# A change to a kernel

A Trainium2 kernel in raw Bass. Each change is traced through the code before it is run; then its result is given, and at the end why.

## The inputs

From the reference program:

~~~python
D_MODEL = 1024
BATCH = 1
SEQ = 256
DEPTH = 2
N_META = 16
BLOCK = 128
MLA_HEADS = 4
Q_LORA = 256
KV_LORA = 256
QK_NOPE = 128
QK_ROPE = 64
QK_HEAD = QK_NOPE + QK_ROPE
V_HEAD = 128
MLA_WIDTH = MLA_HEADS * V_HEAD
RET_HEADS = 4
RET_HEAD = 128
RET_WIDTH = RET_HEADS * RET_HEAD
MIX_WIDTH = MLA_WIDTH + RET_WIDTH
IN_SIZES = (Q_LORA, KV_LORA, QK_ROPE, RET_WIDTH, RET_WIDTH, RET_WIDTH, RET_WIDTH)
N_IN = sum(IN_SIZES)
D_FF = -(-(8 * D_MODEL) // (3 * 256)) * 256
ROPE_BASE = 10000.0
EPS = 1e-6
NEG_INF = -1e30
GRID_W = 64
CTX_LEN = 256
N_MIXERS = 3
N_POOL_LAYERS = len(range(0, DEPTH, N_MIXERS))
N_DIFF_LAYERS = len(range(1, DEPTH, N_MIXERS))
N_NAT_LAYERS = len(range(2, DEPTH, N_MIXERS))
D_FF_2 = ((8 * D_MODEL // 3 + 255) // 256) * 256
N_MOD = 9
POOL_WINDOWS = (2, 4, 8, 16)
POOL_GROUPS = len(POOL_WINDOWS)
POOL_GW = D_MODEL // POOL_GROUPS
DIFF_HEADS = 8
DIFF_HD = D_MODEL // DIFF_HEADS // 2
NAT_HEADS = 16
NAT_HD = D_MODEL // NAT_HEADS
def setup_inputs(seed=0):
    out = dict(first_inputs(seed))
    for name, value in second_inputs(seed + 1).items():
        if name != "x":
            out[name + "_2"] = value
    return out
def setup_inputs(seed=0):
    import zlib
    import numpy as np
    out = dict(_drawn_inputs(seed))
    spreads = {}
    factors = {'q_a_norm_g': 4.433,
     'q_norm_g': 4.878,
     'k_norm_g': 4.316,
     'mla_out_norm_g': 3.22,
     'ret_norm_g': 5.916,
     'ret_norm_b': 5.604,
     'ffn_norm_g': 3.307,
     'ada_b_2': 6.915,
     'pool_scale_2': 23.113,
     'diff_lam_2': 6.103,
     'diff_subln_g_2': 200.0,
     'ctx_2': 3.047,
     'norm_g_2': 4.728,
     'ffn_w_in_2': 2.729,
     'ffn_w_out_2': 2.731}
    for name, (base, spread) in spreads.items():
        noise = np.random.default_rng([zlib.crc32(name.encode()), seed]).standard_normal(out[name].shape)
        drawn = base * np.exp(spread * noise) if base else spread * noise
        out[name] = __import__('jax').numpy.asarray(drawn.astype(out[name].dtype))
    for name, factor in factors.items():
        out[name] = (out[name] * factor).astype(out[name].dtype)
    return out
~~~

## The kernel

This version passes the check below. Parts that the changes do not touch are left out, as marked.

~~~python
from contextlib import ExitStack
import numpy as np
import concourse.bass as bass
from concourse import mybir
F32 = mybir.dt.float32
F32R = mybir.dt.float32r
ALU = mybir.AluOpType
ACT = mybir.ActivationFunctionType
AX = mybir.AxisListType
P = 128
D = 1024
KT = D // P
DEPTH = 2
N_META, SEQ, CTX = 16, 256, 256
T1 = N_META + SEQ
T2 = SEQ + CTX
TALL = N_META + T2
HEADS = 4
LORA_T = 2
ROPE = 64
QK_HEAD = 192
FF_T = 22
FF_A, FF_B = 12, 10
N_MOD = 9
MOD_T = N_MOD * KT
DHEADS = 8
# ... lines 27 to 37 left out
S_LAT, S_RQ, S_RK, S_RV, S_MIX, S_OUT, S_FFN1 = 0, 2, 4, 6, 8, 14, 18
MIX_TILES = (16, 16, 12, 8, 8, 8)
# ... lines 40 to 46 left out
S_QKV = S_F4 + FFN_SLOTS
S_WO = S_QKV + 12
# ... lines 49 to 55 stand in the diff
C_BAND = C_DEC + HEADS * T1
C_EPS = C_BAND + 8 * BAND
NC_ = C_EPS + 2
M_NORM, M_LAT, M_Q, M_K, M_RET, M_MLA, NCOL = 0, 16, 22, 34, 46, 58, 70
def constant_tables():
    t = np.zeros((P, NC_), np.float32)
    t[:, C_ID:C_ID + P] = np.eye(P)
# ... lines 63 to 85 stand in the diff
    n = np.arange(SEQ)
    axis = np.where((i % DHD < DHD // 2)[:, None], (n // GRID_W)[None, :], (n % GRID_W)[None, :])
    rope(C_CD, C_SD, axis, DHD // 2, i % 16)
    for h in range(HEADS):
        g = np.log(1.0 - 2.0 ** (-5.0 - h))
        diff = np.arange(T1)[None, :] - i[:, None]
# ... lines 92 to 102 left out
def build(nc, dram, out):
    ctx = ExitStack()
    with ctx:
        def sb(name, shape, dt=F32, where=ctx, align=32):
            return where.enter_context(nc.sbuf_tensor(name, shape, dt, align_bytes=align))
        def sem(name):
            return ctx.enter_context(nc.semaphore(name))
# ... lines 110 to 116 left out
        sqb = sb("sqb", [P, 4, T2])
        tn = sb("tn", [P, 2, T2])
# ... lines 119 to 123 left out
        tab = sb("tab", [P, NC_])
# ... lines 125 to 140 left out
        with ExitStack() as mix1:
            lat = sb("lat", [P, 4, T1], F32, mix1)
            zq = sb("zq", [P, HEADS, T1], F32, mix1)
            zk = sb("zk", [P, HEADS, T1], F32, mix1)
            zv = sb("zv", [P, HEADS, T1], F32, mix1)
            sgz = sb("sgz", [P, HEADS, T1], F32, mix1)
            kpe = sb("kpe", [P, T1], F32, mix1)
            krp = sb("krp", [P, HEADS, T1], F32, mix1)
            qf = sb("qf", [P, 6, T1], F32, mix1)
# ... lines 150 to 152 left out
            ret_p = sb("ret_p", [P, 2, RET_COLS], F32, mix1)
            ksq = sb("ksq", [P, 4, T1], F32, mix1)
# ... lines 155 to 161 stand in the diff
                ret_flat[:, 0:HEADS * 144].rearrange("p (h n) -> p h n", n=144), zk]
        ksq_flat, zv_flat, sqb_flat = (x[:, :, :].rearrange("p a n -> p (a n)") for x in (ksq, zv, sqb))
        turned = [[sqb_flat[:, 1024:1088]], [sqb_flat[:, 0:512], sqb_flat[:, 512:1024]],
                  [ksq_flat[:, 0:512], zv_flat[:, 0:512], zv_flat[:, 512:1024]]]
        mo = [qf[:, :, :].rearrange("p a n -> p (a n)")[:, 512 * q:512 * (q + 1)] for q in range(3)]
# ... lines 167 to 169 left out
        with ExitStack() as mix3:
            dq = sb("dq", [P, DHEADS, SEQ], F32, mix3)
            dk = sb("dk", [P, DHEADS, T2], F32, mix3)
            dvn = sb("dvn", [P, 4, D], F32, mix3)
            dp = sb("dp", [P, 2, 2, T2], F32, mix3)
            dat = sb("dat", [P, 2, 4, P], F32, mix3)
            dy = sb("dy", [P, T2], F32, mix3)
            dsm = sb("dsm", [P, 6, 32], F32, mix3)
# ... lines 178 to 184 stand in the diff
        mbt = ctx.enter_context(nc.psum_tensor("mbt", [P, 4, 512], F32))
        mb = [mbt[:, i, :] for i in range(4)]
        tab_in, vec_in, tok_in = sem("tab_in"), sem("vec_in"), [sem("tok_in0"), sem("tok_in1")]
        raw_in = [sem("raw_in0"), sem("raw_in1")]
        hi_ready, lo_ready, slot_done, evac_done = sem("hi_ready"), sem("lo_ready"), sem("slot_done"), sem("evac_done")
# ... lines 190 to 207 left out
        qk_sq, q_col, k_col, q_mean, k_mean, q_rcol, k_rcol, k_row, qr_gain = (sem(n) for n in (
            "qk_sq", "q_col", "k_col", "q_mean", "k_mean", "q_rcol", "k_rcol", "k_row", "qr_gain"))
# ... lines 210 to 213 left out
            "mla_s", "mla_ss", "mla_mean", "mla_rcol", "mla_f", "mla_y", "scale_ready"))
# ... lines 215 to 221 stand in the diff
        std_ready, ret_v = sem("std_ready"), sem("ret_v")
# ... lines 223 to 240 left out
        def col(t, c):
            return t[:, c:c + 1]
        def done_at(s):
            return s + 3
# ... lines 245 to 275 left out
        def ada_phases():
            r, turns = {}, [0, 0]
            for f, (it, per) in ADA.items():
                for ph, ((n, final), p) in enumerate(zip(per, PAIRS)):
                    r[f, ph] = (it, n, final, tuple(turns))
                    for count, times in ((n, p - 1), (final, 1)):
                        it += count * times
                        for t in range(count):
                            turns[t % 2] += times
            assert it == DEPTH * MOD_T
            return r
# ... lines 287 to 294 stand in the diff
        MO = [mb[2], mb[0], mb[3]]
# ... lines 296 to 311 left out
        def wait_evac(e, L, i):
            if i in LAST_TILE:
                e.wait_ge(evac_done, done_at(slot_base(L) + LAST_TILE[i]))
            else:
# ... lines 316 to 327 stand in the diff
        M_O = 16
        def k_slot(p):
            return S_QKV + 4 + 2 * p
        def v_slot(p):
# ... lines 332 to 339 stand in the diff
            return S_QKV + 5 + u // 2
        block = ctx.enter_context(nc.Block())
        @block.sync
        def _(sp):
            for k in range(0, KT, KT // 2):
                sp.dma_start(R[:, k:k + KT // 2, 0:T1], dram["tok"][:, k:k + KT // 2, :]).then_inc(tok_in[k // 4], 16)
            sp.dma_start(vec1[:, :], dram["vec1"]).then_inc(vec_in, 16)
            sp.dma_start(tab[:, 0:C_CM], dram["tab"][:, 0:C_CM]).then_inc(tab_in, 16)
            def load(p, b, src, tiles):
                sp.wait_ge(lo_ready, free_at(2 * p + b))
                sp.dma_start(raw[b][:, 0:tiles, :], src).then_inc(raw_in[b], 16)
# ... lines 351 to 355 left out
            def ffn(p0, f):
                half = [FF_A // 2, KT // 2, FF_B // 2, KT // 2]
# ... lines 358 to 364 left out
            for L in range(DEPTH):
                pl = L * (L1_SLOTS // 2)
                for b in range(2):
                    load(pl, b, dram["win"][L, b], SIDE_T)
                if L == 0:
                    sp.dma_start(tab[:, C_CM:NC_], dram["tab"][:, C_CM:NC_]).then_inc(rest_in, 16)
# ... lines 371 to 373 left out
                if L == 0:
                    sp.dma_start(cond[:, :, :], dram["cond"]).then_inc(cond_in, 16)
                    sp.dma_start(lamv[:, :, :], dram["lam"]).then_inc(cond_in, 16)
                    sp.dma_start(vec2[:, :], dram["vec2"]).then_inc(cond_in, 16)
                    sp.dma_start(R[:, :, T1:TALL], dram["ctx"]).then_inc(ctx_in, 16)
                load(pl + 4, 0, dram["mixa"][L], MIX_TILES[0])
# ... lines 380 to 387 stand in the diff
                ffn(pl + S_FFN1 // 2, L)
            ffn(S_F2 // 2, 2)
            for b in range(2):
                load(S_POOL // 2, b, dram["pool"][b], KT)
# ... lines 392 to 400 left out
            for k in range(0, KT, 2):
                sp.wait_ge(out_ready, k // 2 + 1)
                sp.dma_start(out[:, k:k + 2, :], R[:, k:k + 2, N_META:T1]).then_inc(out_done, 16)
            sp.wait_ge(out_done, 4 * 16)
        @block.gpsimd
        def _(pool):
            nc.gpsimd.memset(mhalf[:, :], -0.5).then_inc(half_ready, 1)
            pool.wait_ge(half_ready, 1)
            def load_ada(f):
                for ph in range(4):
                    it, n, final, _ = PHASES[f, ph]
                    if n == 4 and (f, ph) == (2, 0):
                        pool.wait_ge(ada_used, it + 2)
                    def pair(i, count):
                        for r in range(count):
                            pool.wait_ge(ada_used, it + i * n + r + (2 if n == 1 else 1))
                            nc.gpsimd.dma_start(ada_w[r % 2][:, :], dram["ada"][it + i * n + r]).then_inc(ada_in[r % 2], 16)
# ... lines 418 to 427 left out
                nc.gpsimd.tensor_tensor(rcol[:, c:c + cols], mcol[:, c:c + cols], mhalf[:, 0:cols], ALU.pow).then_inc(done, 1)
# ... lines 429 to 435 stand in the diff
                nc.gpsimd.tensor_tensor(ra[:, k % 2, :], tile, tab[:, cc:cc + n], ALU.mult).then_inc(rot_c, 1)
            def context_sum(ks):
                pool.wait_ge(ctx_in, 16)
                sq = tn[:, :, T2 - P:T2]
                for k in ks:
# ... lines 441 to 449 left out
                    nc.gpsimd.tensor_tensor(total, total, sq, ALU.add).then_inc(cs_sum, 1)
            for L in range(DEPTH):
                base = L * L1_SLOTS
# ... lines 453 to 457 left out
                for k in range(8):
                    s = (S_RQ if k < 4 else S_RK) + (k % 4) // 2
                    rope(L * ROPES1, k, rope1(k), T1, rot_a, lambda e, s=s: e.wait_ge(evac_done, done_at(base + s)))
                rope(L * ROPES1, 8, rope1(8), T1, rot_a, lambda e: e.wait_ge(kpe_ready, L + 1))
                for k in (9, 10):
                    rope(L * ROPES1, k, rope1(k), T1, rot_a, lambda e, k=k: e.wait_ge(qr_gain, L * 2 + k - 8))
# ... lines 464 to 493 left out
            def d_rotations(ks):
                for k in ks:
                    rope(DEPTH * ROPES1, k, rope2(k), SEQ, drot_a, lambda e, k=k: e.wait_ge(evac_done, done_at(rope2_slot(k))))
# ... lines 497 to 508 left out
        def _(pe):
# ... lines 510 to 584 left out
            def gemm_part(b, hi, lo, c, ks, ready, r0, done=False):
                a = slice(c * SEQ, (c + 1) * SEQ)
                for k in ks:
                    pe.wait_ge(ready, r0 + k + 1)
# ... lines 589 to 623 left out
            def gemm_first(p, b, kt, mt, hi, lo, n, ready, r0, order=None, part=(True, True)):
# ... lines 625 to 628 left out
                for i, k in enumerate(order):
                    first, final = part[0] and i == 0, part[1] and i == len(order) - 1
                    pe.wait_ge(ready, r0 + i + 1)
# ... lines 632 to 639 left out
            def gemm(p, b, kt, mt, hi, lo, n, ready=None, r0=0, early=None, thin=None, between=None):
                s = 2 * p + b
                if ready is not None:
                    pe.wait_ge(ready, r0 + kt - 2)
# ... lines 644 to 648 left out
                for m in range(mt):
# ... lines 650 to 654 left out
                    for k in range(kt):
                        if ready is not None and m == 0 and k >= kt - 2:
                            pe.wait_ge(ready, r0 + k + 1)
# ... lines 658 to 668 left out
            def ffn(p0, f, xi, n, after, before=None):
                hi, lo = xn(0, n)
                mh, ml = mid(n)
                for half, (up, cnt) in enumerate(((FF_A // 2, FF_A), (FF_B // 2, FF_B))):
# ... lines 673 to 697 left out
                    with pe.Fori(0, KT // 2 - halved) as i:
                        for b in range(2):
                            gemm(p0 + i, b, cnt, 1, mh, ml, n, mid_ready, f * FF_T + (0 if half == 0 else FF_A))
                    p0 = p0 + KT // 2
                    if halved:
                        for b in range(2):
# ... lines 704 to 715 stand in the diff
                norm(2 * L)
# ... lines 717 to 725 stand in the diff
                            o, z = VT[j][0:tn_, h * P:(h + 1) * P], zv[:, h, t0:t0 + tn_]
                            if r:
                                last = nc.tensor.transpose(o, z, ident)
                            else:
                                last = mm(o, z, tab[:, C_CENTRE:C_CENTRE + P], start=True, stop=True)
                        last.then_inc(vt_ready, 1)
                def tile_gemm(i, j0, kt, hi, lo, ks=None, thin=None):
                    ks = ks or range(kt)
                    s = slot_base(L) + (sum(i > t for t in LAST_TILE))
                    if ks[0] == 0:
                        pe.wait_ge(lo_ready, done_at(s))
                        if i < 2:
                            pe.wait_ge(evac_done, done_at(base + S_RV))
# ... lines 739 to 763 left out
                pe.wait_ge(evac_done, done_at(base + 1))
                gemm(pl + 1, 1, KT, 2, hi, lo, T1, thin=lat_thin)
# ... lines 766 to 774 stand in the diff
                    for m in range(2):
                        tile_gemm(T_KV + 2 * h + m, j0 + m * LORA_T, LORA_T, lambda k: cn_hi[:, LORA_T + k, :],
                                  lambda k: cn_lo[:, LORA_T + k, :])
                def r_scores(h):
                    pe.wait_ge(rope_done, L * ROPES1 + 4 + h + 1)
# ... lines 780 to 787 left out
                def r_pv(h):
# ... lines 789 to 791 left out
                    else:
                        pe.wait_ge(evac_done, done_at(base + S_RV + 1))
# ... lines 794 to 814 left out
                def r_thin(k):
                    for i in range(2 * k - 4, 2 * k - 2) if k >= 2 else ():
                        t0 = TT1[i // HEADS][0]
                        last = mm(RO[0][:, i:i + 1], sqb[:, i % HEADS, t0:t0 + P], ones[:, 0:1], start=True, stop=True)
                        if i == 11:
                            last.then_inc(ret_col, 1)
# ... lines 821 to 834 stand in the diff
                pe.wait_ge(lat_ready, L * 4 + 4)
                kv_gemm(0, 4)
                r_pv(0)
                kv_gemm(1, 8)
# ... lines 839 to 850 stand in the diff
                pe.wait_ge(qk_sq, L * 19 + 19)
# ... lines 852 to 902 left out
                pe.wait_ge(rope_done, L * ROPES1 + 11)
# ... lines 904 to 1044 left out
            ffn(S_F3 // 2, 3, 6, T2, 6, 7)
            ffn(S_F4 // 2, 4, 7, T2, 7, 8)
            hq, lq = xn(0, SEQ)
# ... lines 1048 to 1063 stand in the diff
                    o = gp[0][m][:, 0:T2]
                    j = m * KT + k
# ... lines 1066 to 1085 left out
            def wo_part(j, ms):
                s = S_WO + j
                if ms[0] == 0:
                    pe.wait_ge(lo_ready, done_at(s))
# ... lines 1090 to 1096 stand in the diff
                    if j == 3 and m == 7:
# ... lines 1098 to 1112 left out
            def d_scores(u):
                h, q = DUNITS[u]
                pe.wait_ge(rope_done, r0 + DHEADS + h + 1)
# ... lines 1116 to 1143 left out
                    last = nc.tensor.transpose(mb[2][:, i * P:(i + 1) * P], dy[:, i * P:(i + 1) * P], ident)
                last.then_inc(o_turn, 1)
# ... lines 1146 to 1156 stand in the diff
            v_part(0, 3)
            for u in range(UNITS):
# ... lines 1159 to 1162 left out
                if p < 4:
                    if i < 2:
# ... lines 1165 to 1172 stand in the diff
                if u >= 4 and i == 0:
                    o_turned(u // 4 - 1)
# ... lines 1175 to 1189 left out
        def _(act):
# ... lines 1191 to 1195 left out
            def square(ni, m, s, side):
# ... lines 1197 to 1200 left out
                A(sqb[:, side, 0:n], R[:, m, c0:c0 + n], ACT.Square).then_inc(sq_ready, 1)
            def norm1(ni):
                n = NORMS[ni][1]
                for k in range(KT):
                    act.wait_ge(t_ready, tiled(ni) + k + 1)
                    A(xn_hi[:, k, 0:n], tn[:, k % 2, 0:n], ACT.Copy).then_inc(xh_ready, 1)
            def square_x(ni, m):
                act.wait_ge(res_x, 2 * ended(ni) + m - (KT - 2) + 1)
                act.wait_ge(sq_used, summed(ni) + m + 1)
                A(sqb[:, m % 2, 0:SEQ], R[:, m, N_META:T1], ACT.Square).then_inc(xq_ready, 1)
            def square_ctx(ni, m, s):
                act.wait_ge(evac_done, done_at(s))
                act.wait_ge(sq_used, summed(ni) + m + 1)
                A(sqb[:, m % 2, SEQ:T2], R[:, m, T1:TALL], ACT.Square).then_inc(sq_ready, 1)
# ... lines 1215 to 1236 left out
            def out_slots(s0, ni, tiles, halves=False):
# ... lines 1238 to 1241 left out
                for g in range(4):
# ... lines 1243 to 1247 left out
                    if g == 3:
                        act.wait_ge(slot_done, done_at(s0 + 3))
                        late_high(4)
                        late_high(5)
                    act.wait_ge(evac_done, done_at(s0 + g))
# ... lines 1253 to 1259 left out
            def ffn(p0, n, nxt, ni, late=None):
                for half, (up, cnt) in enumerate(((FF_A // 2, FF_A), (FF_B // 2, FF_B))):
                    j0 = (late or 0) * FF_T + (0 if half == 0 else FF_A)
                    def silu(p, j, b):
                        if late is None:
                            act.wait_ge(slot_done, done_at(2 * p + b))
                            A(sg[:, b, 0:n], gp[b][0][:, 0:n], ACT.Silu).then_inc(sg_ready, 1)
# ... lines 1267 to 1315 left out
                    for b in range(2):
# ... lines 1317 to 1320 left out
                        if half == 1 and b == 0:
                            square(ni, KT - 2, 2 * p0 - 2, b)
            def layer1(L):
                base = L * L1_SLOTS
                pl = L * (L1_SLOTS // 2)
                def nxt(s):
# ... lines 1327 to 1332 stand in the diff
                    ops = [(d, gp[b][m][:, 0:T1], func) for m, d in enumerate(dst)]
                    if square is not None:
                        ops += [(d, gp[b][m][:, 0:T1], ACT.Square) for m, d in enumerate(square)]
# ... lines 1336 to 1350 left out
                def ret_out(h):
                    act.wait_ge(rpv_done, L * HEADS + h + 1)
                    A(zq[:, h, :], RO[h % 2][:, 0:T1], ACT.Copy).then_inc(ro_ready, 1)
                def ret_square(h):
                    act.wait_ge(k_col, L + 1)
                    act.wait_ge(ro_ready, L * HEADS + h + 1)
                    A(sqb[:, h, 0:T1], zq[:, h, :], ACT.Square).then_inc(osq_ready, 1)
                norm1(2 * L)
                for j in range(2):
                    copies(S_LAT + j, [lat[:, 2 * j, :], lat[:, 2 * j + 1, :]], square=[qsq[:, 2 * j, :], qsq[:, 2 * j + 1, :]])
# ... lines 1361 to 1366 stand in the diff
                            A(cn_hi[:, i, :], lat[:, i, :], ACT.Copy).then_inc(lat_h, 1)
                tile(T_KPE, kpe[:, :])
                v_evac(0)
                for m in range(4):
                    tile(T_Q + m, qf[:, m, :])
# ... lines 1372 to 1421 left out
                for h in range(HEADS):
                    act.wait_ge(y_f, L * HEADS + h + 1)
                    A(xn_hi[:, HEADS + h, 0:T1], zq[:, h, :], ACT.Copy).then_inc(y_h, 1)
# ... lines 1425 to 1466 left out
            def pool_squares(c, ks):
                for k in ks:
# ... lines 1469 to 1477 left out
                    A(sqb[:, k % 4, 0:SEQ], r, ACT.Square).then_inc(pool_sq, 1)
# ... lines 1479 to 1519 left out
            def q_evac(s):
                b = s % 2
                act.wait_ge(slot_done, done_at(S_QKV + s))
# ... lines 1523 to 1528 stand in the diff
                    last = A(dk[:, 2 * p + m, :], gp[0][m][:, :], ACT.Copy)
# ... lines 1530 to 1549 left out
            def o_square(g):
# ... lines 1551 to 1553 left out
                A(sqb[:, 0, :], mb[3][:, :], ACT.Square).then_inc(o_sq, 1)
            def o_high(g):
                act.wait_ge(o_turn, g + 1)
                for i in range(2):
                    A(oh[:, 2 * g + i, :], mb[2][:, i * SEQ:(i + 1) * SEQ], ACT.Identity, scale=subg[:, 0:1]).then_inc(o_hi, 1)
# ... lines 1559 to 1567 stand in the diff
            split(v_slot(1) // 2, 1, SIDE_T)
            for u in range(UNITS):
                fresh = u % 2 == 0 and 2 <= u <= 14
                s = step_slot(u)
# ... lines 1572 to 1577 stand in the diff
                if u < UNITS - 1:
                    d_exp(u + 1)
# ... lines 1580 to 1587 left out
            def wo_square(m):
# ... lines 1589 to 1593 left out
                A(sqb[:, m % 2, 0:SEQ], R[:, m, N_META:T1], ACT.Square).then_inc(sq_ready, 1)
# ... lines 1595 to 1605 left out
        def _(dve):
# ... lines 1607 to 1618 left out
            def add_square(ni, m, side):
# ... lines 1620 to 1623 left out
                V.tensor_tensor(ssum[:, 0:n], ssum[:, 0:n], sqb[:, side, 0:n], ALU.add).then_inc(sq_used, 1)
            def norm_columns(ni):
                cols = len(token_tiles(NORMS[ni][1]))
                dve.wait_ge(col_done, 2 * whole(ni) + 1)
                V.tensor_scalar(mpart[:, 0:cols], mb[0][:, 0:cols], 1.0 / D, EPS, ALU.mult, ALU.add).then_inc(part_ready, 1)
# ... lines 1629 to 1633 left out
            def half_columns(ni, c):
# ... lines 1635 to 1637 left out
                V.tensor_scalar(mpart[:, 0:2], mb[0][:, 0:2], 1.0 / D, EPS, ALU.mult, ALU.add).then_inc(hpart_ready, 1)
# ... lines 1639 to 1644 left out
            def halved_end(p0, ni, gate, tiles):
# ... lines 1646 to 1654 left out
                V.tensor_tensor(ssum[:, 0:SEQ], ssum[:, 0:SEQ], sqb[:, 0, 0:SEQ], ALU.add).then_inc(xs_used, 1)
# ... lines 1656 to 1671 left out
                V.tensor_tensor(ssum[:, SEQ:T2], ssum[:, SEQ:T2], sqb[:, 0, SEQ:T2], ALU.add).then_inc(sq_used, 1)
# ... lines 1673 to 1676 left out
            def scaled_half(ni, c, k):
                l, which = HALF_MOD[ni]
                t_sem, _, done, x0 = half_of(ni, c)
# ... lines 1680 to 1685 left out
            def lo_half(ni, c, k):
                l, which = HALF_MOD[ni]
                _, h_sem, done, x0 = half_of(ni, c)
                a = slice(c * SEQ, (c + 1) * SEQ)
                dve.wait_ge(h_sem, x0 + k + 1)
                V.scalar_tensor_tensor(xn_lo[:, k, a], tn[:, k % 2, a], mods[:, l * MOD_T + 3 * which * KT + k, c:c + 1],
                                       xn_hi[:, k, a].bitcast(F32), ALU.add, ALU.subtract).then_inc(done, 1)
# ... lines 1693 to 1739 left out
            def ada(it, b, turn):
# ... lines 1741 to 1744 left out
                V.tensor_tensor_reduce(ada_w[b][:, :], ada_w[b][:, :], cond[:, 1, :], 1.0, 0.0,
                                       ALU.mult, ALU.add, macc[:, b, 1:2]).then_inc(ada_sum, 1)
                dve.wait_ge(ada_sum, it + 1)
                V.tensor_tensor(mods[:, bass.ds(it, 1), :], macc[:, b:b + 1, :],
                                vec2[:, bass.ds(W_ADAB + it, 1)].unsqueeze(2).to_broadcast([P, 1, 2]), ALU.add).then_inc(ada_used, 1)
            def ffn(p0, f, n, residual, nxt, ni, gate=None, late=(), scaled_by=None):
                def modulation(ph, i, b, ends=None):
                    it, n, final, turns = PHASES.get((f, ph), (0, 0, 0, None))
                    ends = isinstance(i, int) if ends is None else ends
                    count = final if ends else n
# ... lines 1755 to 1761 left out
                for half, (up, cnt) in enumerate(((FF_A // 2, FF_A), (FF_B // 2, FF_B))):
                    j0 = f * FF_T + (0 if half == 0 else FF_A)
                    def hidden_scaled(p, j, b):
                        dve.wait_ge(slot_done, done_at(2 * p + b))
                        V.tensor_tensor(sg[:, b, 0:n], gp[b][0][:, 0:n], ssum[:, 0:n], ALU.mult).then_inc(gate_scaled, 1)
                        if not isinstance(j, int) or j0 + j >= 2:
                            dve.wait_ge(mid_ready, j0 + j - 1)
                        V.tensor_tensor(midf[:, b, 0:n], gp[b][1][:, 0:n], ssum[:, 0:n], ALU.mult).then_inc(evac_done, 1)
# ... lines 1770 to 1773 left out
                    def hidden(p, j, b):
                        dve.wait_ge(sg_ready, j0 + j + 1)
                        V.tensor_tensor(midf[:, b, 0:n], sg[:, b, 0:n], gp[b][1][:, 0:n], ALU.mult).then_inc(evac_done, 1)
# ... lines 1777 to 1899 left out
            def gated_residual(l, which, n):
                def go(s, m, b, bank=0, last=True):
                    if bank == 0:
                        dve.wait_ge(slot_done, done_at(s))
                    for c in range(n // SEQ):
                        r = R[:, m, N_META + c * SEQ:N_META + (c + 1) * SEQ]
                        x = V.scalar_tensor_tensor(r, gp[b][bank][:, c * SEQ:(c + 1) * SEQ],
                                                   gcol[:, (l * 3 + which) * KT + m, c:c + 1], r, ALU.mult, ALU.add)
# ... lines 1908 to 1920 stand in the diff
                def nxt(s):
                    split(pl + (s + 2) // 2, s % 2, SIDE_T)
                def mix_split(i):
                    split((slot_base(L) + i) // 2, i % 2, MIX_TILES[i])
                def mean(c, rows_, bank, b0, cols, width, done=None):
# ... lines 1926 to 1950 left out
                for s in range(4, 8):
# ... lines 1952 to 1958 stand in the diff
                        cn_low(2 * s - 12)
                        cn_low(2 * s - 11)
                def q_squares(n):
                    for m in (2 * n, 2 * n + 1):
                        wait_evac(dve, L, T_Q + m)
                        V.tensor_tensor(qsq[:, m, :], qf[:, m, :], qf[:, m, :], ALU.mult).then_inc(qk_sq, 1)
# ... lines 1965 to 1973 left out
                def k_squares(h):
                    if h == 2:
                        dve.wait_ge(rope_done, L * ROPES1 + 11)
                    wait_evac(dve, L, T_KV + 2 * h)
                    V.tensor_tensor(ksq[:, h, :], kf[:, h, :], kf[:, h, :], ALU.mult).then_inc(qk_sq, 1)
                    dve.wait_ge(qk_sq, L * 19 + 12 + 2 * h)
                    V.tensor_tensor(ksq[0:64, h, :], ksq[0:64, h, :], qsq[0:64, 6, :], ALU.add).then_inc(qk_sq, 1)
                wait_evac(dve, L, T_KPE)
                V.tensor_tensor(qsq[:, 6, :], kpe[:, :], kpe[:, :], ALU.mult).then_inc(qk_sq, 1)
                V.tensor_scalar(kpe[:, :], kpe[:, :], col(lv, V_KR), None, ALU.mult).then_inc(kpe_ready, 1)
                q_squares(0)
# ... lines 1985 to 1991 stand in the diff
                    a = slice(64 * (h % 2), 64 * (h % 2) + 64)
                    V.tensor_tensor(qsq[a, h, :], qsq[a, h, :], qsq[a, 4 + h // 2, :], ALU.add).then_inc(qk_sq, 1)
                for k in (4, 5):
                    V.tensor_scalar(qf[:, k, :], qf[:, k, :], col(lv, V_QR), None, ALU.mult).then_inc(qr_gain, 1)
                decay(1)
                k_squares(0)
# ... lines 1998 to 2004 stand in the diff
                k_squares(3)
# ... lines 2006 to 2088 left out
                dve.wait_ge(evac_done, done_at(base + S_MIX + 5))
# ... lines 2090 to 2118 left out
                if L == DEPTH - 1:
                    dve.wait_ge(cs_col, 1)
                    V.tensor_scalar(mcol[:, M_CTX:M_CTX + 2], mb[3][:, 0:2], 1.0 / D, EPS, ALU.mult, ALU.add).then_inc(cs_mean, 1)
# ... lines 2122 to 2132 left out
            def lambda_products():
                dve.wait_ge(cond_in, 48)
                for j in range(2):
                    V.tensor_tensor_reduce(sqb[:, 2, j * DHD:(j + 1) * DHD], lamv[:, 2 * j, :], lamv[:, 2 * j + 1, :], 1.0, 0.0,
                                           ALU.mult, ALU.add, lams[:, j:j + 1]).then_inc(lam_dve, 1)
                V.tensor_scalar(subg[:, :], vec2[:, W_SUB:W_SUB + 1], 1.0 - LAM_INIT, None, ALU.mult).then_inc(lam_ready, 1)
            def lambda_sum():
# ... lines 2140 to 2142 left out
                V.tensor_scalar(lams[:, 5:6], lams[:, 4:5], -LAM_INIT, None, ALU.add).then_inc(lam_ready, 1)
# ... lines 2144 to 2230 left out
            r0 = DEPTH * ROPES1
# ... lines 2232 to 2237 left out
            def d_mix(u):
# ... lines 2239 to 2245 left out
                V.scalar_tensor_tensor(dp[:, u % 2, 0, :], dp[:, u % 2, 1, :], dsm[:, 4, u:u + 1], dp[:, u % 2, 0, :],
                                       ALU.mult, ALU.add).then_inc(pn_ready, 1)
            def o_stats(g):
# ... lines 2249 to 2252 left out
                V.tensor_reduce(dsm[:, 5, a], sqb[:, 0, :].rearrange("p (u n) -> p u n", n=P), AX.X, ALU.add).then_inc(o_ss, 1)
# ... lines 2254 to 2257 left out
                V.tensor_scalar(mcol[:, M_O + 4 * g:M_O + 4 * g + 4], dsm[:, 5, a], EPS, None, ALU.add).then_inc(o_mean, 1)
# ... lines 2259 to 2268 left out
            def o_low(g):
                dve.wait_ge(o_hi, 2 * g + 2)
                for i in range(2):
                    V.scalar_tensor_tensor(ol[:, 2 * g + i, :], mb[2][:, i * SEQ:(i + 1) * SEQ], subg[:, 0:1],
# ... lines 2273 to 2279 stand in the diff
            d_rotations(range(4, DHEADS))
            split(k_slot(1) // 2, 0, SIDE_T)
            d_rotations((DHEADS, DHEADS + 1))
# ... lines 2283 to 2336 left out
def lay_out(a):
# ... lines 2338 to 2341 left out
    win, mixa, mixb, mixc, rg, wout = [], [], [], [], [], []
    for l in range(DEPTH):
# ... lines 2344 to 2346 left out
        kpe = slots(tiles_of(np.concatenate([w[:, 512:576]] * 2, axis=1)), 1)[0]
# ... lines 2348 to 2351 left out
        mixa.append(np.concatenate([kpe, q[0], q[1]], axis=1))
        mixb.append(np.concatenate([q[2], kv[0], kv[1], kv[2]], axis=1))
        mixc.append(np.concatenate([kv[3], gate[0]], axis=1))
# ... lines 2355 to 2402 left out
def kernel(**inputs):
# ... lines 2404 to 2407 left out
    dram = {k[3:]: nc.dram_tensor(k, v.shape, F32, kind="ExternalInput").ap() for k, v in arrays.items()}
# ... lines 2409 to 2412 left out
~~~

## The check

Each version is built for the chip and then run in the instruction-level simulator with its race detector on. The run must end, and the outputs must be finite and agree with the reference within bounds. A version can fail by a data race, a semaphore race, a deadlock, NaN or inf, wrong values, a read of memory that it has not written, or a refusal by the build. The simulator fills memory that was never written with NaN and refuses most reads of bytes that still belong to an earlier tile.

## Change 1, to the kernel above

~~~diff
--- before.py
+++ after.py
@@ -49,7 +49,7 @@
 S_F5 = S_WO + 4
 V_ATTN, V_QA, V_KVA, V_QN, V_QR, V_KN, V_KR, V_MO, V_RGN, V_RB, V_FFN, NV1 = 0, 8, 10, 12, 13, 14, 15, 16, 20, 24, 28, 36
 W_NORM, W_PS, W_SUB, W_FIN, W_ADAB, NV2 = 0, 48, 56, 57, 65, 209
-C_ID, C_ONES, C_SEL0, C_SEL1, C_PM, C_PR, C_PD, C_MASK, C_CENTRE, C_CM = 0, 128, 896, 897, 256, 384, 512, 640, 768, 898
+C_ID, C_ONES, C_MASK, C_CENTRE, C_SEL0, C_SEL1, C_CM = 0, 128, 256, 384, 512, 513, 514
 C_SM, C_CR, C_SR, C_CD, C_SD = C_CM + T1, C_CM + 2 * T1, C_CM + 3 * T1, C_CM + 4 * T1, C_CM + 4 * T1 + SEQ
 C_DEC = C_SD + SEQ
 BAND = 136
@@ -63,23 +63,15 @@
     t[:, C_ONES:C_ONES + P] = 1.0
     t[:64, C_SEL0] = 1.0
     t[64:, C_SEL1] = 1.0
-    def swap(col, half):
-        for i in range(P):
-            if i % (2 * half) < half:
-                t[i + half, col + i] = -1.0
-            else:
-                t[i - half, col + i] = 1.0
-    swap(C_PM, ROPE // 2)
-    swap(C_PR, P // 2)
-    swap(C_PD, 16)
     i = np.arange(P)
     t[:, C_MASK:C_MASK + P] = np.where(i[None, :] > i[:, None], np.float32(NEG), 0.0)
     t[:, C_CENTRE:C_CENTRE + P] = np.eye(P) - 1.0 / P
     def rope(cc, cs, pos, dim, part):
+        half = dim // 2
         inv = (np.float32(10000.0) ** (-np.arange(0, dim, 2, dtype=np.float32) / np.float32(dim))).astype(np.float32)
         ang = (pos.astype(np.float32) * inv[part][:, None]).astype(np.float32)
         t[:, cc:cc + pos.shape[-1]] = np.cos(ang)
-        t[:, cs:cs + pos.shape[-1]] = np.sin(ang)
+        t[:, cs:cs + pos.shape[-1]] = np.where((i % dim < half)[:, None], -np.sin(ang), np.sin(ang))
     tok = np.arange(T1)[None, :]
     rope(C_CM, C_SM, tok, ROPE, i % (ROPE // 2))
     rope(C_CR, C_SR, tok, P, i % (P // 2))
@@ -155,7 +147,7 @@
             sm = sb("sm", [P, 8, 12], F32, mix1)
             gqk = sb("gqk", [P, 1], F32, mix1)
         kf = lat
-        rot_a, rot_b = tn[:, :, 0:T1], ksq[:, 2:4, :]
+        rot_a = tn[:, :, 0:T1]
         qsq = sqb[:, :, :].rearrange("p a n -> p (a n)")[:, 0:7 * T1].rearrange("p (a n) -> p a n", n=T1)
         ret_flat = ret_p[:, :, :].rearrange("p a n -> p (a n)")
         prob = [ret_flat[:, 640:704].rearrange("p (h n) -> p h n", n=16),
@@ -178,7 +170,7 @@
         with ExitStack() as mix4:
             oh = sb("oh", [P, DHEADS, SEQ], F32R, mix4)
             ol = sb("ol", [P, DHEADS, SEQ], F32R, mix4)
-        drot_a, drot_b = tn[:, :, 0:SEQ], tn[:, :, SEQ:T2]
+        drot_a = tn[:, :, 0:SEQ]
         gpt = ctx.enter_context(nc.psum_tensor("gpt", [P, 4, 512], F32))
         gflat = [gpt[:, i, :] for i in range(4)]
         gp = [gflat[0:2], gflat[2:4]]
@@ -215,7 +207,8 @@
         mla_ot, mo_hi, mo_lo = sem("mla_ot"), sem("mo_hi"), sem("mo_lo")
         tile_done, tile_evac = sem("tile_done"), sem("tile_evac")
         kpe_ready = sem("kpe_ready")
-        perm_ready, rot_c, rot_s, rope_done = sem("perm_ready"), sem("rot_c"), sem("rot_s"), sem("rope_done")
+        swap_in, swap2_in = [sem("swap_in0"), sem("swap_in1")], [sem(f"swap2_in{i}") for i in range(4)]
+        rot_c, rot_s, rope_done = sem("rot_c"), sem("rot_s"), sem("rope_done")
         vt_ready, v_ready = sem("vt_ready"), sem("v_ready")
         rs_ready, rp_ready, rpv_done, ro_ready = sem("rs_ready"), sem("rp_ready"), sem("rpv_done"), sem("ro_ready")
         osq_ready = sem("osq_ready")
@@ -287,8 +280,6 @@
         PHASES = ada_phases()
         ROPES1 = 11
         TT1 = token_tiles(T1)
-        ROT = [mb[0], mb[3]]
-        ROT2 = [mb[0], mb[1]]
         RS = [mb[2], mb[3]]
         RO = [gflat[2], gflat[3]]
         VT = [mb[1], mb[2], mb[3]]
@@ -316,12 +307,12 @@
                 e.wait_ge(tile_evac, ordinary(L, i))
         def rope1(k):
             if k < 8:
-                return (zq if k < 4 else zk)[:, k % 4, :], C_PR, C_CR, C_SR
+                return (zq if k < 4 else zk)[:, k % 4, :], C_CR, C_SR
             if k == 8:
-                return kpe[:, :], C_PM, C_CM, C_SM
-            return qf[:, 4 + k - 9, :], C_PM, C_CM, C_SM
+                return kpe[:, :], C_CM, C_SM
+            return qf[:, 4 + k - 9, :], C_CM, C_SM
         def rope2(k):
-            return (dq if k < DHEADS else dk)[:, k % DHEADS, 0:SEQ], C_PD, C_CD, C_SD
+            return (dq if k < DHEADS else dk)[:, k % DHEADS, 0:SEQ], C_CD, C_SD
         DUNITS = [(h, q) for h in range(DHEADS) for q in range(2)]
         UNITS = len(DUNITS)
         GROUPS = UNITS // 4
@@ -332,8 +323,21 @@
             return S_QKV + 5 + 2 * p
         def rope2_slot(k):
             return S_QKV + k // 2 if k < DHEADS else k_slot((k - DHEADS) // 2)
-        def rope2_bank(k):
-            return mb[1 + k % 2] if k < DHEADS + 2 else gp[0][k % 2]
+        def swapped1(k):
+            return ksq[:, k % 4 if k < 8 else 3 if k == 10 else 2, :]
+        def swapped2(k):
+            i = k // 2
+            side = sqb[:, i % 4 if i < 4 else 1 + (i - 4) % 3, :]
+            return side[:, (k % 2) * SEQ:(k % 2 + 1) * SEQ]
+        def swap_parts(half):
+            return [(a, a ^ half) for a in range(0, P, half)]
+        SWAPS1 = [2] * 4 + [4, 4]
+        def wait_swap(e, L, k):
+            n = k // 2 if k < 8 else 4 if k == 8 else 5
+            e.wait_ge(swap_in[n % 2], 16 * (L * sum(SWAPS1[n % 2::2]) + sum(SWAPS1[n % 2:n + 1:2])))
+        def wait_swap2(e, k):
+            i = k // 2
+            e.wait_ge(swap2_in[i % 4], 16 * (P // 16) * (i // 4 + 1))
         def wo_bank(m):
             return gflat[m % 4][:, (m // 4) * SEQ:(m // 4 + 1) * SEQ]
         def step_slot(u):
@@ -380,8 +384,16 @@
                 load(pl + 4, 1, dram["mixb"][L], MIX_TILES[1])
                 load(pl + 5, 0, dram["mixc"][L], MIX_TILES[2])
                 load(pl + 5, 1, dram["rg"][L, 0], MIX_TILES[3])
-                for b in range(2):
-                    load(pl + 6, b, dram["rg"][L, 1 + b], MIX_TILES[4 + b])
+                sp.wait_ge(kpe_ready, L + 1)
+                sp.wait_ge(rope_done, L * ROPES1 + 8)
+                for a, c in swap_parts(ROPE // 2):
+                    sp.dma_start(swapped1(8)[a:a + ROPE // 2, :], kpe[c:c + ROPE // 2, :]).then_inc(swap_in[0], 16)
+                load(pl + 6, 0, dram["rg"][L, 1], MIX_TILES[4])
+                sp.wait_ge(qr_gain, L * 2 + 2)
+                sp.wait_ge(rope_done, L * ROPES1 + 9)
+                for a, c in swap_parts(ROPE // 2):
+                    sp.dma_start(ksq[a:a + ROPE // 2, 2:4, :], qf[c:c + ROPE // 2, 4:6, :]).then_inc(swap_in[1], 16)
+                load(pl + 6, 1, dram["rg"][L, 2], MIX_TILES[5])
                 with sp.Fori(0, 2) as i:
                     for b in range(2):
                         load(pl + S_OUT // 2 + i, b, dram["wout"][L, i * 2 + b], SIDE_T)
@@ -429,7 +441,7 @@
             def norm(ni):
                 inverse_rms(chain(ni), len(token_tiles(NORMS[ni][1])))
             def rope(r0, k, item, n, ra, ready):
-                tile, _, cc, _ = item
+                tile, cc, _ = item
                 ready(pool)
                 if k >= 2:
                     pool.wait_ge(rope_done, r0 + k - 1)
@@ -704,12 +716,6 @@
                             gemm_half(p0 - 1, b, cnt, 0, mh, ml, 0, half_done)
                         gemm_half(p0 - 1, 0, cnt, 1, mh, ml, 1, slot_done, 5, lambda: half_columns(before, 0))
                         gemm_half(p0 - 1, 1, cnt, 1, mh, ml, 1, slot_done, 3, lambda: half_rows(before, 0))
-            def perm(r0, k, item, n, ready, bank):
-                tile, cp, _, _ = item
-                ready(pe)
-                if k >= 2:
-                    pe.wait_ge(rot_s, r0 + k - 1)
-                mm(bank[:, 0:n], tab[:, cp:cp + P], tile, start=True, stop=True).then_inc(perm_ready, 1)
             def layer1(L):
                 base = L * L1_SLOTS
                 pl = L * (L1_SLOTS // 2)
@@ -717,9 +723,6 @@
                 hi, lo = xn(0, T1)
                 gemm_first(pl, 0, KT, 2, hi, lo, T1, xn_ready, 2 * L * KT)
                 gemm(pl, 1, KT, 2, hi, lo, T1)
-                def rotations(ks, s):
-                    for k in ks:
-                        perm(L * ROPES1, k, rope1(k), T1, lambda e: e.wait_ge(evac_done, done_at(base + s)), ROT[k % 2])
                 def v_turn(r):
                     for j, (t0, tn_) in enumerate(MTOK if r else TOK):
                         for h in range(HEADS):
@@ -766,9 +769,8 @@
                 pe.wait_ge(lat_rcol, L + 1)
                 for j in range(2):
                     rows(mb[1 + j], M_LAT + 3 * j, TT1, 1).then_inc(lat_row, 1)
-                for s, ks in ((S_RK, (0, 1)), (S_RK + 1, (2, 3)), (S_RV, (4, 5)), (S_RV + 1, (6, 7))):
+                for s in (S_RK, S_RK + 1, S_RV, S_RV + 1):
                     gemm(pl + s // 2, s % 2, KT, 2, hi, lo, T1)
-                    rotations(ks, s - 2)
                 def q_gemm(i, j0):
                     tile_gemm(i, j0, LORA_T, lambda k: cn_hi[:, k, :], lambda k: cn_lo[:, k, :])
                 def kv_gemm(h, j0):
@@ -821,14 +823,12 @@
                 first, second = range(0, KT // 2), range(KT // 2, KT)
                 tile_gemm(T_KPE, 0, KT, hi, lo)
                 pe.wait_ge(lat_t, L * 4 + 4)
-                pe.wait_ge(rot_s, L * ROPES1 + 8)
                 pe.wait_ge(evac_done, done_at(base + S_RV + 1))
                 v_turn(0)
                 pe.wait_ge(lat_ready, L * 4 + LORA_T)
                 for m in range(4):
                     q_gemm(T_Q + m, KT + m * LORA_T)
                 r_scores(0)
-                perm(L * ROPES1, 8, rope1(8), T1, lambda e: e.wait_ge(kpe_ready, L + 1), ROT2[0])
                 for m in range(2):
                     q_gemm(T_Q + 4 + m, m * LORA_T)
                 r_scores(1)
@@ -839,12 +839,9 @@
                 r_scores(2)
                 r_pv(1)
                 kv_gemm(2, 12)
-                for k in (9, 10):
-                    perm(L * ROPES1, k, rope1(k), T1, lambda e, k=k: e.wait_ge(qr_gain, L * 2 + k - 8), ROT2[k % 2])
                 r_scores(3)
                 kv_gemm(3, 0)
                 r_pv(2)
-                pe.wait_ge(rot_s, L * ROPES1 + 11)
                 pe.wait_ge(qk_sq, L * 19 + 11)
                 gate(0, first, q_thin)
                 r_pv(3)
@@ -1048,16 +1045,11 @@
             ha, la = xn(0, T2)
             gemm_pair_x(S_QKV // 2, 8, hq, lq, 8 * KT, True)
             r0 = DEPTH * ROPES1
-            def d_rotations(ks):
-                for k in ks:
-                    perm(r0, k, rope2(k), SEQ, lambda e, k=k: e.wait_ge(evac_done, done_at(rope2_slot(k))), rope2_bank(k))
             def k_part(p, m, ks):
                 s = k_slot(p)
                 if m == 0 and ks[0] == 0:
                     pe.wait_ge(lo_ready, done_at(s))
                     pe.wait_ge(evac_done, free_at(s))
-                    if p >= 2:
-                        pe.wait_ge(rot_s, r0 + DHEADS + 2 * p)
                 for k in ks:
                     if p == 0 and m == 0:
                         pe.wait_ge(xc_ready, ctx_tiles(8) + k + 1)
@@ -1090,7 +1082,6 @@
                     pe.wait_ge(o_lo, 2 * j + 2)
                     if j == 0:
                         pe.wait_ge(evac_done, done_at(k_slot(3)))
-                        pe.wait_ge(rot_s, r0 + 2 * DHEADS)
                 for m in ms:
                     if j == 0 and m == 2:
                         pe.wait_ge(evac_done, done_at(v_slot(3)))
@@ -1146,11 +1137,8 @@
             for b in range(2):
                 gemm(S_QKV // 2 + 1, b, KT, 2, hq, lq, SEQ)
             k_part(0, 0, range(KT))
-            d_rotations(range(4))
             k_part(0, 1, range(KT))
-            d_rotations(range(4, DHEADS))
             v_part(0, 0)
-            d_rotations((DHEADS, DHEADS + 1))
             v_part(0, 1)
             d_scores(0)
             v_part(0, 2)
@@ -1165,8 +1153,6 @@
                         k_part(p, i, range(0, 3))
                     else:
                         v_part(p, 2 * i - 4)
-                        if i == 2:
-                            d_rotations((DHEADS + 2 * p, DHEADS + 2 * p + 1))
                 else:
                     wo_part(i // 2, (4 * (i % 2), 4 * (i % 2) + 1))
                 d_pv(u)
@@ -1327,6 +1313,13 @@
                     split(pl + (s + 2) // 2, s % 2, SIDE_T)
                 def mix_split(i):
                     split((slot_base(L) + i) // 2, i % 2, MIX_TILES[i])
+                def swap(s):
+                    z, m = zq if s < S_RK else zk, 2 * (s % 2)
+                    act.wait_ge(evac_done, done_at(base + s))
+                    if s >= S_RK:
+                        act.wait_ge(rope_done, L * ROPES1 + 2 * (s - S_RK) + 2)
+                    for a, c in swap_parts(P // 2):
+                        nc.scalar.dma_start(ksq[a:a + P // 2, m:m + 2, :], z[c:c + P // 2, m:m + 2, :]).then_inc(swap_in[s % 2], 16)
                 def copies(s, dst, func=ACT.Copy, square=None, then_split=True):
                     act.wait_ge(slot_done, done_at(base + s))
                     b = s % 2
@@ -1361,6 +1354,8 @@
                 for s0, z in ((S_RQ, zq), (S_RK, zk), (S_RV, zv)):
                     for j in range(2):
                         copies(s0 + j, [z[:, 2 * j, :], z[:, 2 * j + 1, :]])
+                        if z is not zv:
+                            swap(s0 + j)
                     if s0 == S_RK:
                         for i in range(4):
                             act.wait_ge(lat_t, L * 4 + i + 1)
@@ -1523,6 +1518,15 @@
                 for m in range(2):
                     last = A(dq[:, 2 * s + m, :], gp[b][m][:, 0:SEQ], ACT.Copy)
                 last.then_inc(evac_done, 1)
+            def swap2(i):
+                s = rope2_slot(2 * i)
+                z, m = dq if i < 4 else dk, 2 * (i % 4)
+                act.wait_ge(evac_done, done_at(s))
+                if i >= 4:
+                    act.wait_ge(rope_done, DEPTH * ROPES1 + (4 if i == 4 else 6 if i == 5 else 8 if i == 6 else 10))
+                to = sqb[:, i % 4 if i < 4 else 1 + (i - 4) % 3, :].rearrange("p (h n) -> p h n", n=SEQ)
+                for a, c in swap_parts(16):
+                    nc.scalar.dma_start(to[a:a + 16, :, :], z[c:c + 16, m:m + 2, 0:SEQ]).then_inc(swap2_in[i % 4], 16)
             def k_evac(p):
                 act.wait_ge(slot_done, done_at(k_slot(p)))
                 for m in range(2):
@@ -1559,9 +1563,11 @@
             for s in range(4):
                 q_evac(s)
                 split((S_QKV + s) // 2 + 1, s % 2, SIDE_T)
+                swap2(s)
                 if s in (0, 2):
                     norm2_half(8, 1, 1, 1, range(1, 3) if s == 0 else range(3, KT))
             k_evac(0)
+            swap2(4)
             split(k_slot(1) // 2, 0, SIDE_T)
             d_exp(0)
             v_evac(0)
@@ -1572,6 +1578,7 @@
                 if fresh and u <= 12:
                     if u % 4 == 2:
                         k_evac((u + 2) // 4)
+                        swap2(4 + (u + 2) // 4)
                     else:
                         v_evac(u // 4)
                 d_at(u)
@@ -1908,13 +1915,13 @@
                     if last:
                         x.then_inc(evac_done, 1)
                 return go
-            def rope(r0, k, item, n, ra, rb, bank):
-                tile, _, _, cs = item
-                dve.wait_ge(perm_ready, r0 + k + 1)
-                V.tensor_tensor(rb[:, k % 2, :], bank[:, 0:n], tab[:, cs:cs + n], ALU.mult).then_inc(rot_s, 1)
+            def rope(r0, k, item, n, ra, rb, arrived):
+                tile, _, cs = item
+                arrived(dve)
+                V.tensor_tensor(rb, rb, tab[:, cs:cs + n], ALU.mult).then_inc(rot_s, 1)
                 dve.wait_ge(rot_s, r0 + k + 1)
                 dve.wait_ge(rot_c, r0 + k + 1)
-                V.tensor_tensor(tile, ra[:, k % 2, :], rb[:, k % 2, :], ALU.add).then_inc(rope_done, 1)
+                V.tensor_tensor(tile, ra[:, k % 2, :], rb, ALU.add).then_inc(rope_done, 1)
             def layer1(L):
                 base = L * L1_SLOTS
                 pl = L * (L1_SLOTS // 2)
@@ -1952,7 +1959,7 @@
                     if s < 7:
                         nxt(s)
                     for k in (2 * s - 8, 2 * s - 7):
-                        rope(L * ROPES1, k, rope1(k), T1, rot_a, rot_b, ROT[k % 2])
+                        rope(L * ROPES1, k, rope1(k), T1, rot_a, swapped1(k), lambda e, k=k: wait_swap(e, L, k))
                     if s == 7:
                         nxt(s)
                     if s >= 6:
@@ -1985,7 +1992,7 @@
                 q_squares(1)
                 decay(0)
                 mix_split(2)
-                rope(L * ROPES1, 8, rope1(8), T1, rot_a, rot_b, ROT2[0])
+                rope(L * ROPES1, 8, rope1(8), T1, rot_a, swapped1(8), lambda e: wait_swap(e, L, 8))
                 q_squares(2)
                 dve.wait_ge(qk_sq, L * 19 + 7)
                 for h in range(HEADS):
@@ -1998,7 +2005,7 @@
                 decay(2)
                 k_squares(1)
                 for k in (9, 10):
-                    rope(L * ROPES1, k, rope1(k), T1, rot_a, rot_b, ROT2[k % 2])
+                    rope(L * ROPES1, k, rope1(k), T1, rot_a, swapped1(k), lambda e, k=k: wait_swap(e, L, k))
                 k_squares(2)
                 decay(3)
                 mix_split(3)
@@ -2273,7 +2280,7 @@
                                            oh[:, 2 * g + i, :].bitcast(F32), ALU.mult, ALU.subtract).then_inc(o_lo, 1)
             def d_rotations(ks):
                 for k in ks:
-                    rope(r0, k, rope2(k), SEQ, drot_a, drot_b, rope2_bank(k))
+                    rope(r0, k, rope2(k), SEQ, drot_a, swapped2(k), lambda e, k=k: wait_swap2(e, k))
             dve.wait_ge(xc_ready, ctx_tiles(9))
             d_rotations(range(4))
             split(v_slot(0) // 2, 1, SIDE_T)
~~~

### Trace

1. The diff, in order.
   - Constants: C_PM, C_PR and C_PD go, and C_CM moves from 898 to 514.
   - `constant_tables`: the swap matrices go and the sine table takes a sign.
   - `rot_b`, `drot_b`: removed.
   - Semaphores: `perm_ready` goes; `swap_in` (2) and `swap2_in` (4) arrive.
   - `ROT`, `ROT2`, `rope2_bank`: removed. `rope1`/`rope2` return three items.
   - New helpers: `swapped1` (ksq), `swapped2` (sqb), `swap_parts`, `SWAPS1`, `wait_swap`, `wait_swap2`.
   - SP: 4 + 4 SBUF-to-SBUF DMAs for kpe and qf[4:6], set among the mix loads.
   - Pool `rope`: unpacking only.
   - PE: `perm`, `rotations`, `d_rotations` and five `rot_s` waits go.
   - ACT: `swap` (zq, zk to ksq) and `swap2` (dq, dk to sqb).
   - DVE: `rope` multiplies the arrived copy in place, then adds.

2. Algebra. The old column i held -1 at row i+half for the low half and +1 at row i-half otherwise, so the product was -x[i+half] or x[i-half]. The new sine is negative where `i % dim < half`. With dim 128, 64, 32, the halves are 64, 32, 16. `swap_parts(half)` gives (a, a^half): (0,64),(64,0); then (0,32),(32,0),(64,96),(96,64); then eight pairs of 16. These match the three sign patterns, and `DHD // 2` is 32. Values agree.

3. Table layout. ID 0–127, ONES 128–255, MASK 256–383, CENTRE 384–511, SEL 512 and 513, C_CM 514: no overlap. Both table loads use C_CM as their cut, so ID, ONES, MASK, CENTRE and SEL stay in the first. Does the DVE newly read the rest early? Its sine multiply preceded its `rot_c` wait before too, and the removed `perm` lines had no wait on `rest_in`. The DVE's own `rest_in` wait is in no printed line, so nothing is concluded from it; the change removes no such wait.

4. Layer 1 counts. `SWAPS1` = [2,2,2,2,4,4]. Waits at L=0: n=0, 32 on sem 0; n=1, 32 on sem 1; n=2 and 3, 64; n=4 (k=8), 16*8=128 on sem 0; n=5 (k=9,10), 128 on sem 1. Each semaphore gains 8*16 per layer, which is the L term. `swap(s)` uses s%2: slots 2,3,4,5 give 0,1,0,1. Matches.

5. Can later DMAs fill an earlier wait? The Trainium skill's DMA page warns that DMAs sharing a semaphore can do so. Slot 4's copies wait `rope_done` 0+2, so the DVE has already met 32 on sem 0. Slot 5's wait 4, after 32 on sem 1. The kpe copies wait 8, after both 64s. The qf copies wait 9. Each wait asks for the total of everything issued so far, so each full count means landed data. Closed.

6. Reuse of ksq. Slot 2 writes tiles 0:2 for k=0,1; slot 3 writes 2:4 for k=2,3; slot 4 overwrites 0:2 after ropes 0,1; slot 5 overwrites 2:4 after ropes 2,3. kpe goes to tile 2 after rope 7. The qf copy writes 2:4 after rope 8, and `swapped1(9)` is tile 2, `swapped1(10)` tile 3, as the copy lays them. Does `k_squares` collide? h=0,1 write tiles 0,1, last used by ropes 4,5, which the DVE's own `rot_s` waits in ropes 6 to 8 cover; h=2 waits `rope_done` +11, and h=3 follows. Closed.

7. Sources. zq/zk copies wait `evac_done, done_at(base + s)`; kpe waits `kpe_ready`; qf waits `qr_gain` L*2+2, both tiles. The DVE overwrites a tile only after `arrived`, which counts every DMA of the pair, including those that read the other half. No read is overtaken.

8. ACT against DVE in layer 1. ACT in `swap(4)` waits for ropes 0,1. The DVE at s=4 first runs `nxt(4)`, the low part of slot 6, whose high part belongs to ACT's `copies(4)`, called before `swap(4)`. The body of `copies` past its head is partly left out; its `then_split=True` default places the split there. Ropes 0,1 need slot 2's DMAs, issued earlier, and Pool's products, whose own waits in `rope` are for evacuations. `swap(5)` likewise needs ropes 2,3, preceded by `nxt(5)`. At s=6, `cn_low` needs `lat_h`, which ACT reaches after `swap(5)`. No cycle.

9. SP. Before the kpe DMAs come loads for mix slots 2 and 3, which wait on the splits of mix 0 and 1: `nxt(6)` and `nxt(7)`. The DVE's `mix_split(2)`, just before rope 8, therefore has its data. `load(pl+6, 0)` needs that split, already done. `qr_gain` comes after rope 8 and asks for nothing from mix 4. The printed order then has `k_squares(1)`, ropes 9,10, `k_squares(2)`, `mix_split(3)`; the last frees `load(pl+6, 1)`, which now follows the qf swap. kv tiles 0–2 are in mix 1 and kv3 in mix 2. No cycle.

10. Diff layer counts. Each `swap2` issues 8 DMAs, 128 in all. Waits: i=0..3, 128 on sem i; i=4..7, 256 on sem i-4. Second use of sem 0 comes after `rope_done` 4, sem 1 after 6, sem 2 after 8, sem 3 after 10, all past the first waits. Sides: i=0..3 take 0..3; i=4,5,6,7 take 1,2,3,1, whose previous owners are ropes 2–3, 4–5, 6–7, 8–9. The waits 4, 6, 8, 10 cover exactly those. `dk` pairs 2*(i%4) equal the `k_evac(p)` pairs, and u=2,6,10 give i=5,6,7.

11. Other users of sqb. Could `swap2(0)` hit squares of the context norm? ACT runs `norm2_half` for tiles from 1 at s=0, just after `swap2(0)`. Tile 0 of that half must have come earlier in ACT's order, and it depends on the complete sum of squares; its call is left out. `o_square` uses side 0 only, while i≥4 avoids side 0, and ropes 0,1 precede. `wo_square` writes sides 0,1 after residuals that need every score, and `d_scores` waits `r0 + DHEADS + h + 1`. `lambda_products` writes side 2, and its call position is left out; nothing printed puts it beside these DMAs.

12. Diff layer deadlock. `swap2(4)` waits for ropes 0–3, which need swaps 0,1 and `xc_ready`; ACT's share of the latter ends at s=2. The DVE's `split(v_slot(0) // 2, 1)` uses ACT's s=3 high part. Its `split(k_slot(1) // 2, 0)` comes after ropes 4–7 and needs ACT past `swap2(4)`, which needs only ropes 0–3. Later swaps wait on ropes 4–9, before the loop. Closed.

13. Removed PE waits. `rot_s` +8 and +11 guarded perm results in mb[0], mb[3] and mb[0], mb[1]; those writes and DVE reads are gone. `v_turn` keeps `lat_t` +4 for the row banks mb[1], mb[2]. In the diff layer, gp[0] held perm output for p≥1, also gone; `free_at` and `done_at(k_slot(3))` remain.

14. Legality. The DMAs are fp32 to fp32, issued from SP and ACT, with partitions in dim 0 and unit last step: [64,2,272], [32,272], [32,2,272], [16,2,256], with 512 = 2*256. Descriptor counts are tiny. The DVE's two SBUF inputs and output all start at partition 0. SBUF shrinks by 384 columns.

15. Weighing. No count, side or order is found broken. The riskiest new access is `swap2` writing sqb while side 1 is reused by i=4 and i=7; the `rope_done` waits 4 and 10 close it. The residue is left-out users of sqb and ksq, with a data race as the likeliest failure if one exists. The forecast is a pass.

Verdict before the run: it passes the check (chance of passing: 86 in 100).

### Result

The version passed the check. It also gave the right result on a Trainium2 chip.

## Why change 1 passed

A near version failed with a semaphore race:

~~~text
SemaphoreRace: DVE (I-12489) waits for semaphore $191 swap_in >= 32, which can be met by Activation (I-9845) (incremented it to 16), Activation (I-9846) (incremented it to 32) and also by Activation (I-9854) (incremented it to 48), Activation (I-9855) (incremented it to 64): on hardware the wait may pass after either.
~~~

From that version to this one (the hunks that bear on the fault; 4 others are left out):

~~~diff
--- before.py
+++ after.py
@@ -208,5 +208,6 @@
         tile_done, tile_evac = sem("tile_done"), sem("tile_evac")
         kpe_ready = sem("kpe_ready")
-        swap_in, swap2_in, rot_c, rot_s, rope_done = sem("swap_in"), sem("swap2_in"), sem("rot_c"), sem("rot_s"), sem("rope_done")
+        swap_in, swap2_in = [sem("swap_in0"), sem("swap_in1")], [sem(f"swap2_in{i}") for i in range(4)]
+        rot_c, rot_s, rope_done = sem("rot_c"), sem("rot_s"), sem("rope_done")
         vt_ready, v_ready = sem("vt_ready"), sem("v_ready")
         rs_ready, rp_ready, rpv_done, ro_ready = sem("rs_ready"), sem("rp_ready"), sem("rpv_done"), sem("ro_ready")
@@ -332,9 +333,10 @@
             return [(a, a ^ half) for a in range(0, P, half)]
         SWAPS1 = [2] * 4 + [4, 4]
-        def swaps_done(L, k):
+        def wait_swap(e, L, k):
             n = k // 2 if k < 8 else 4 if k == 8 else 5
-            return 16 * (L * sum(SWAPS1) + sum(SWAPS1[:n + 1]))
-        def swaps2_done(k):
-            return 16 * 8 * (k // 2 + 1)
+            e.wait_ge(swap_in[n % 2], 16 * (L * sum(SWAPS1[n % 2::2]) + sum(SWAPS1[n % 2:n + 1:2])))
+        def wait_swap2(e, k):
+            i = k // 2
+            e.wait_ge(swap2_in[i % 4], 16 * (P // 16) * (i // 4 + 1))
         def wo_bank(m):
             return gflat[m % 4][:, (m // 4) * SEQ:(m // 4 + 1) * SEQ]
@@ -386,10 +388,10 @@
                 sp.wait_ge(rope_done, L * ROPES1 + 8)
                 for a, c in swap_parts(ROPE // 2):
-                    sp.dma_start(swapped1(8)[a:a + ROPE // 2, :], kpe[c:c + ROPE // 2, :]).then_inc(swap_in, 16)
+                    sp.dma_start(swapped1(8)[a:a + ROPE // 2, :], kpe[c:c + ROPE // 2, :]).then_inc(swap_in[0], 16)
                 load(pl + 6, 0, dram["rg"][L, 1], MIX_TILES[4])
                 sp.wait_ge(qr_gain, L * 2 + 2)
                 sp.wait_ge(rope_done, L * ROPES1 + 9)
                 for a, c in swap_parts(ROPE // 2):
-                    sp.dma_start(ksq[a:a + ROPE // 2, 2:4, :], qf[c:c + ROPE // 2, 4:6, :]).then_inc(swap_in, 16)
+                    sp.dma_start(ksq[a:a + ROPE // 2, 2:4, :], qf[c:c + ROPE // 2, 4:6, :]).then_inc(swap_in[1], 16)
                 load(pl + 6, 1, dram["rg"][L, 2], MIX_TILES[5])
                 with sp.Fori(0, 2) as i:
@@ -1318,5 +1320,5 @@
                         act.wait_ge(rope_done, L * ROPES1 + 2 * (s - S_RK) + 2)
                     for a, c in swap_parts(P // 2):
-                        nc.scalar.dma_start(ksq[a:a + P // 2, m:m + 2, :], z[c:c + P // 2, m:m + 2, :]).then_inc(swap_in, 16)
+                        nc.scalar.dma_start(ksq[a:a + P // 2, m:m + 2, :], z[c:c + P // 2, m:m + 2, :]).then_inc(swap_in[s % 2], 16)
                 def copies(s, dst, func=ACT.Copy, square=None, then_split=True):
                     act.wait_ge(slot_done, done_at(base + s))
@@ -1525,5 +1527,5 @@
                 to = sqb[:, i % 4 if i < 4 else 1 + (i - 4) % 3, :].rearrange("p (h n) -> p h n", n=SEQ)
                 for a, c in swap_parts(16):
-                    nc.scalar.dma_start(to[a:a + 16, :, :], z[c:c + 16, m:m + 2, 0:SEQ]).then_inc(swap2_in, 16)
+                    nc.scalar.dma_start(to[a:a + 16, :, :], z[c:c + 16, m:m + 2, 0:SEQ]).then_inc(swap2_in[i % 4], 16)
             def k_evac(p):
                 act.wait_ge(slot_done, done_at(k_slot(p)))
@@ -1958,5 +1960,5 @@
                         nxt(s)
                     for k in (2 * s - 8, 2 * s - 7):
-                        rope(L * ROPES1, k, rope1(k), T1, rot_a, swapped1(k), swap_in, swaps_done(L, k))
+                        rope(L * ROPES1, k, rope1(k), T1, rot_a, swapped1(k), lambda e, k=k: wait_swap(e, L, k))
                     if s == 7:
                         nxt(s)
~~~

The place most likely to break was the completion count of the swap DMAs. `swap(2)` and `swap(3)` wait only for `evac_done`, so both pairs can be in flight before rope 0. In the near version both pairs incremented one `swap_in`, and the DVE waited for 32. The message names I-9845 and I-9846, which reach 32, and also I-9854 and I-9855. These are likely the slot 2 and slot 3 pairs; the message does not name the tiles.

The Trainium skill's DMA page gives the rule: completion is not FIFO, and increments of a later DMA can fill an earlier DMA's count. It asks for one semaphore per in-flight slot.

Here `.then_inc(swap_in[s % 2], 16)` separates the two slots. `swap(4)` reuses semaphore 0 only after `rope_done` +2, and `swap(5)` reuses semaphore 1 after +4, past the DVE waits of 32. The kpe and qf copies wait for +8 and +9, so each target (32, 64, 128) equals everything then issued on its semaphore in layer 0.

`swap2_in[i % 4]` does the same for the four q pairs, and its second uses wait for rope counts 4, 6, 8 and 10. The near version was not run on a chip as far as is shown.

The trace in hindsight. Step 5 decided it, with steps 4 and 10 supplying the counts, which recount correctly.

Step 9 is false in "`load(pl+6, 0)` needs that split, already done". SP has then waited for `kpe_ready` and `rope_done` +8, while `mix_split(2)` stands after both and before rope 8, whose increment is the ninth. The split may be pending. It needs nothing later from SP, so there is still no cycle.

Steps 5 and 6 do not work out reuse of `swap_in` and `ksq` at the layer boundary. Step 3 (`rest_in`), step 8 (body of `copies`) and step 11 (first norm tile, the call of `lambda_products`) rest partly on left-out lines. The pass settles these doubts for the simulator, and the correct chip result agrees.

To carry over. When a change moves data by DMAs counted on a shared semaphore, list every DMA that can be in flight at each wait. Every increment on that semaphore that the wait's target does not count must be ordered after the wait or after the increments that it counts, or the slots need separate semaphores.
